# A change to a kernel

A Trainium2 kernel in raw Bass. Each change is traced through the code before it is run; then its result is given, and at the end why.

## The inputs

From the reference program:

~~~python
D_MODEL = 1024
BATCH = 1
SEQ = 512
DEPTH = 1
HG_HEADS = 4
HG_DIM = 128
HG_WIDTH = HG_HEADS * HG_DIM
HG_CHUNK = 64
AT_HEADS = 8
AT_KV_GROUPS = 2
AT_HEAD_DIM = 64
AT_WIDTH = AT_HEADS * AT_HEAD_DIM
AT_KV_WIDTH = AT_KV_GROUPS * AT_HEAD_DIM
Q_LORA = 256
IDX_HEADS = 8
IDX_DIM = 64
TOPK_MAX = 256
Q_BLOCK = 128
REL_BUCKETS = 32
REL_MAX_DIST = 128
D_FF = 4 * D_MODEL
EPS = 1e-6
IN_WIDTHS = (HG_WIDTH, HG_WIDTH, HG_WIDTH, HG_WIDTH,
             Q_LORA, AT_KV_WIDTH, AT_KV_WIDTH,
             IDX_DIM, IDX_HEADS,
             D_MODEL, D_MODEL)
IN_COLS = sum(IN_WIDTHS)
kernel_name = "hybrid_hgrn2_dsa_gated_block"
_drawn_inputs = setup_inputs
def setup_inputs(seed: int = 0) -> dict:
    key = jax.random.key(seed)
    ks = jax.random.split(key, 20)
    f32 = jnp.float32
    def w(k, shape, fan_in):
        return jax.random.normal(k, shape, f32) * (fan_in ** -0.5)
    def gain(k, shape):
        return 1.0 + 0.02 * jax.random.normal(k, shape, f32)
    return {
        "x": jax.random.normal(ks[0], (BATCH, SEQ, D_MODEL), f32),
        "attn_norm_g": gain(ks[1], (DEPTH, D_MODEL)),
        "w_in": w(ks[2], (DEPTH, D_MODEL, IN_COLS), D_MODEL),
        "hgrn_lb_logits": jax.random.normal(ks[3], (DEPTH + 1, HG_WIDTH), f32),
        "hgrn_norm_g": gain(ks[4], (DEPTH, HG_WIDTH)),
        "w_up_hgrn": w(ks[5], (DEPTH, HG_WIDTH, D_MODEL), HG_WIDTH),
        "q_norm_g": gain(ks[6], (DEPTH, Q_LORA)),
        "w_uq": w(ks[7], (DEPTH, Q_LORA, AT_WIDTH), Q_LORA),
        "w_iq": w(ks[8], (DEPTH, Q_LORA, IDX_HEADS * IDX_DIM), Q_LORA),
        "idx_k_norm_g": gain(ks[9], (DEPTH, IDX_DIM)),
        "idx_k_norm_b": 0.02 * jax.random.normal(ks[10], (DEPTH, IDX_DIM), f32),
        "rel_bias": 0.5 * jax.random.normal(ks[11], (REL_BUCKETS, AT_HEADS), f32),
        "w_up_attn": w(ks[12], (DEPTH, AT_WIDTH, D_MODEL), AT_WIDTH),
        "w_o": w(ks[13], (DEPTH, D_MODEL, D_MODEL), D_MODEL),
        "mlp_norm_g": gain(ks[14], (DEPTH, D_MODEL)),
        "w_mlp_in": w(ks[15], (DEPTH, D_MODEL, D_FF), D_MODEL),
        "w_mlp_out": w(ks[16], (DEPTH, D_FF, D_MODEL), D_FF),
        "final_norm_g": gain(ks[17], (D_MODEL,)),
    }
def setup_inputs(seed=0):
    import zlib
    import numpy as np
    out = dict(_drawn_inputs(seed))
    spreads = {}
    factors = {'hgrn_norm_g': 8.0,
     'q_norm_g': 6.429,
     'idx_k_norm_g': 6.682,
     'idx_k_norm_b': 7.197,
     'mlp_norm_g': 3.286,
     'final_norm_g': 2.863}
    for name, (base, spread) in spreads.items():
        noise = np.random.default_rng([zlib.crc32(name.encode()), seed]).standard_normal(out[name].shape)
        drawn = base * np.exp(spread * noise) if base else spread * noise
        out[name] = __import__('jax').numpy.asarray(drawn.astype(out[name].dtype))
    for name, factor in factors.items():
        out[name] = (out[name] * factor).astype(out[name].dtype)
    return out
~~~

## The kernel

This version passes the check below. Parts that the changes do not touch are left out, as marked.

~~~python
from contextlib import ExitStack
import numpy as np
import concourse.bass as bass
from concourse import mybir
F32 = mybir.dt.float32
F32R = mybir.dt.float32r
I32 = mybir.dt.int32
ALU = mybir.AluOpType
ACT = mybir.ActivationFunctionType
AX = mybir.AxisListType
P = 128
T = 512
D = 1024
NT = T // P
KD_ = D // P
HG = 4
# ... lines 17 to 19 left out
AH, DH = 8, 64
GR = 2
QL = 256
IH = 8
# ... lines 24 to 26 left out
EPS = 1e-6
# ... lines 28 to 30 left out
SLAB = 1024
SLOTS = 4
# ... lines 33 to 37 left out
NPLAN = len(PLAN)
FB = 512
NFB = F // FB
# ... lines 41 to 49 left out
TI = T - P
BT_LEN = P + WIN
def build(nc, x, slabs, vecs, consts, onehot, rel_bias, final_g, out):
    with ExitStack() as ctx:
        at = [0]
        base = 16512
        def place(name, off_kb, cols, dt=F32, rows=P):
# ... lines 57 to 60 left out
        whi = [place(f"whi{s}", 16 + 4 * s, SLAB, F32R) for s in range(SLOTS)]
        wlo = [place(f"wlo{s}", 32 + 4 * s, SLAB, F32R) for s in range(SLOTS)]
# ... lines 63 to 119 left out
        acc = {p: place(f"acc{p}", 104 + 4 * i, SLAB) for i, p in enumerate((2, 3, 6, 4, 5))}
        hf32 = place("hf32", 104, KD_ * T)
        d1 = place("d1", 145, SLAB)
# ... lines 123 to 128 left out
        fg = place("fg", 199.5, D)
# ... lines 130 to 143 left out
        mhalf = small[:, 216:220]
# ... lines 145 to 147 left out
        ssf, rsf = small[:, 234:238], small[:, 238:242]
        ssh = small[:, 255:256]
        ssg, r2y, nr2y = small[:, 242:246], small[:, 246:250], small[:, 0:4]
# ... lines 151 to 153 left out
        bank = [ctx.enter_context(nc.psum_tensor(f"bank{b}", [P, 512], F32)) for b in range(8)]
# ... lines 155 to 160 left out
        hi_done, lo_done, lod_done, slab_used = sem("hi_done"), sem("lo_done"), [sem(f"lod_done{q}") for q in range(SLOTS)], sem("slab_used")
        full = [sem(f"full{b}") for b in range(8)]
        free = [sem(f"free{b}") for b in range(8)]
        const_in, fg_in, y_in, out_done = sem("const_in"), sem("fg_in"), sem("y_in"), sem("out_done")
# ... lines 165 to 172 left out
        S = {n: sem(n) for n in names.split()}
        SQ_X, SQ_CQ, SQ_HG, SQ_Y, SQ_F = 0, NT, 2 * NT, 2 * NT + 4 * HG, 3 * NT + 4 * HG
# ... lines 175 to 319 left out
        MB2 = [uses[4 + t] + 1 for t in range(NT)]
        by_count, seen = {}, 0
        for n, (kind, j) in enumerate(PLAN):
# ... lines 323 to 326 left out
        BY_DMA = range(n_hg, n_gb + 6)
        NLO = NPLAN - len(BY_DMA) - 1
        def split_done(n):
# ... lines 330 to 333 left out
            return lo_done, n + 1 - sum(m in BY_DMA or m == 1 for m in range(n))
        def used_up(n):
# ... lines 336 to 338 left out
            return full[b], u + 1
        NST = NFB - 2
        WPB = 14
        W0 = 4 + 7
        def ring(j):
            return (NPLAN + j) % SLOTS
        UP_BANK = (3, 2, 3, 2, 3, 0, 3)
        PBANKS = ((4, 5), (6, 7), (0, 1), (2, 3), (0, 1), (2, 3), (0, 1))
        KEPT = (0, 1)
        USE_0 = [4, 4, 3, 3]
        USE_B = [4, 3, 4, 6]
        UP_OFF = (0, 0, 1, 1, 2, 0, 3)
# ... lines 351 to 357 stand in the diff
            return it * USE_B[b] + (MB + USE_0[b] + off)
        def up_use(q, it):
            return bank_use(UP_BANK[q], UP_OFF[q], it)
        def out_use(p, q, it):
            return bank_use(PBANKS[p][q], OUT_OFF[p, q], it)
        def product_full(p, q, it):
            b = PBANKS[p][q]
            return full[b], it + (MB2[b - 4] + 2) if p in KEPT else out_use(p, q, it) + 1
        def up_op(q, it):
            return it * WPB + (W0 + q + 1)
        def out_op(pos, it):
            at_ = pos if isinstance(it, int) and it < 0 else (1, 2, 3, 0, 4, 5, 6)[pos]
            return it * WPB + (W0 + 7 + at_ + 1)
        def last_op(k, it):
            return it * WPB + (W0 + 7 + k + 1)
        def raw_count(m, it):
            return it * 16 + 16 * ((NPLAN + m) // SLOTS + 2)
        def loop_blocks(eng, first, body, last):
            first()
            with eng.Fori(0, NST, 1) as it:
                body(it)
            last(NST)
# ... lines 380 to 384 left out
        def rows_hi(h):
            return slice(64 * (h % 2), 64 * (h % 2) + 64)
        def rows_lo(h):
            return slice(64 - 64 * (h % 2), 128 - 64 * (h % 2))
        def slab_view(t, s, kt):
            return t[s][:, :].rearrange("p (k c) -> p k c", k=kt)
# ... lines 391 to 425 left out
        hh3 = hh[:, :].rearrange("p (k t) -> p k t", k=4)
        hl3 = hl[:, :].rearrange("p (k t) -> p k t", k=4)
# ... lines 428 to 435 left out
        y3 = y[:, :].rearrange("p (t c) -> p t c", t=NT)
        ys3 = ys[:, :].rearrange("p (t c) -> p t c", t=NT)
# ... lines 438 to 452 left out
        out_t = out.rearrange("b (t p) d -> (b t) p d", p=P)
        block = ctx.enter_context(nc.Block())
        @block.sync
        def _(sp):
            for t in range(NT):
                if t == 2:
                    sp.dma_start(ident, consts[:, K_IDENT:K_IDENT + P]).then_inc(ident_in, 16)
                sp.dma_start(xs3[:, t, :], x_t[t]).then_inc(x_in[t], 16)
            sp.dma_start(vec[:, :], vecs).then_inc(vec_in, 16)
            def load(n):
                s = n % SLOTS
                if n >= SLOTS:
                    sp.wait_ge(*split_done(n - SLOTS))
                if n == SLOTS:
                    sp.wait_ge(S["lo1_done"], 1)
                sp.dma_start(raw[s][:, :], slabs[n]).then_inc(raw_in[s], 16)
# ... lines 469 to 473 left out
            def load_out(k, m, it):
                sp.dma_start(br[k][:, :], mlp_slab(m, it)).then_inc(br_in[k], 16)
# ... lines 476 to 479 left out
            def load_up(m, it):
                load_quarter(raw[ring(m)], m, it).then_inc(raw_in[ring(m)], 16)
            def load_sum(k, t, m, it):
                load_quarter(t, m, it).then_inc(sl_in[k], 16)
            def next_up(it):
                sp.wait_ge(lo_done, NLO + up_op(0, it))
                sp.wait_ge(us_in[3], it * 16 + 16)
                load_up(0, it + 1)
                sp.wait_ge(lo_done, NLO + up_op(1, it))
                sp.wait_ge(us_in[2], it * 16 + 16)
                load_sum(1, s1, 2, it + 1)
                sp.wait_ge(lo_done, NLO + up_op(2, it))
                sp.wait_ge(us_in[4], it * 16 + 16)
                load_sum(2, s2, 0, it + 1)
                sp.wait_ge(lo_done, NLO + up_op(3, it))
                load_sum(4, s4, 1, it + 1)
                sp.wait_ge(lo_done, NLO + up_op(4, it))
                load_up(2, it + 1)
                sp.wait_ge(lo_done, NLO + up_op(6, it))
                load_up(3, it + 1)
                load_up(1, it + 1)
            def next_out(it):
                sp.wait_ge(lo_done, NLO + out_op(2, it))
                load_out("11", 4, it + 1)
                sp.wait_ge(lo_done, NLO + out_op(5, it))
                load_out("22", 7, it + 1)
                sp.wait_ge(ds_in[4], it * 16 + 32)
                load_out("12", 6, it + 1)
                sp.wait_ge(lo_done, NLO + out_op(6, it))
# ... lines 509 to 511 left out
            sp.dma_start(cst[:, P:K_COLS], consts[:, P:K_COLS]).then_inc(const_in, 16)
            sp.dma_start(oneh[:, :], onehot).then_inc(const_in, 16)
            sp.dma_start(rb[:, :], rel_bias).then_inc(const_in, 16)
# ... lines 515 to 519 left out
            sp.wait_ge(full[b], u + 1)
            for k, m in (("12", 6), ("22", 7), ("11", 4), ("21", 5)):
                load_out(k, m, -1)
            for k, t, m in ((1, s1, 2), (2, s2, 0), (4, s4, 1)):
                load_sum(k, t, m, 0)
            for m in range(4):
                sp.wait_ge(lo_done, NLO + m + 1)
                load_up(m, 0)
            next_out(-1)
            with sp.Fori(0, NST, 1) as it:
                next_up(it)
# ... lines 531 to 543 stand in the diff
            pg = [0]
            def chain(ins):
                pg[0] += 1
                ins.then_inc(S["pool_step"], 1)
                pool.wait_ge(S["pool_step"], pg[0])
            def rsqrt_mean(dst, src, n, width):
                chain(pool.tensor_scalar(dst, src, 1.0 / width, EPS, ALU.mult, ALU.add))
                return pool.tensor_tensor(dst, dst, mhalf[:, 0:n], ALU.pow)
            chain(pool.memset(mhalf, -0.5))
            pool.memset(hA[:, :], 0.0).then_inc(S["a_zero"], 1)
            for t in range(NT):
                pool.wait_ge(S["sq_done"], SQ_X + t + 1)
                ss = ssx[:, t:t + 1]
                if t < NT - 1:
                    chain(pool.tensor_scalar(ss, ss, 1.0, EPS, ALU.mult, ALU.add))
                else:
                    pool.wait_ge(S["sqd_done"], 1)
                    chain(pool.tensor_tensor(ss, ss, ssx[:, NT:NT + 1], ALU.add))
                pool.tensor_tensor(rsx[:, t:t + 1], ss, mhalf[:, 0:1], ALU.pow).then_inc(S["rs_done"], 1)
            pool.wait_ge(lo_done, 1)
            pool.tensor_tensor(wlo[0][:, T:SLAB], raw[0][:, T:SLAB], whi[0][:, T:SLAB].bitcast(F32),
                               ALU.subtract).then_inc(S["lo1_done"], 1)
            pool.wait_ge(hi_done, 2)
            pool.tensor_tensor(wlo[1][:, :], raw[1][:, :], whi[1][:, :].bitcast(F32), ALU.subtract).then_inc(S["lo1_done"], 1)
            pool.wait_ge(lo_done, 2)
            chain(pool.memset(mskb[:, :], 1.0))
            for l in range(LEVELS):
                B, H = 2 << l, 1 << l
                m = mskb[:, 64 * l:64 * l + 64]
                chain(pool.affine_select(out=m, in_=m, compare_op=ALU.is_ge, fill=0.0, base=-H,
# ... lines 574 to 576 left out
            def do_side(s):
                if s[0] == "prep":
                    pool.wait_ge(S["sq_done"], SQ_CQ + NT)
# ... lines 580 to 593 left out
                if s[0] == "diff":
# ... lines 595 to 597 left out
                    if l >= 2:
                        b, u = BK["mul", l - 2][1]
                        pool.wait_ge(full[b], u + 1)
# ... lines 601 to 604 left out
                if s[0] == "out":
                    c = s[1]
                    pool.wait_ge(S["sq_done"], SQ_HG + HG * (c + 1))
                    rsqrt_mean(rso[:, 4 * c:4 * c + 4], sso[:, 4 * c:4 * c + 4], 4, P).then_inc(S["ro_done"], 1)
                if s[0] == "attn" and s[1] < NU:
                    u = s[1]
                    i, h = units[u]
                    if u == 0:
                        pool.wait_ge(S["bt_in"], 16)
                        b, n_ = BK["out", NT - 1][0]
                        pool.wait_ge(full[b], n_ + 1)
                    if h == 0:
                        pool.wait_ge(S["am_done"], i + 1)
                    if u >= 2:
                        b, n_ = BK["attn", u - 2][0]
                        pool.wait_ge(free[b], n_ + 1)
# ... lines 621 to 624 left out
                    pool.tensor_tensor(bm[u % 2][:, far:w], bt3[:, h, WIN - (w - far):WIN], sc_of(i)[:, far:w],
                                       ALU.add).then_inc(S["bm_done"], 1)
            def split_by_dma(n):
                if n in BY_DMA:
                    s = n % SLOTS
                    pool.wait_ge(S["neg_done"], n - BY_DMA[0] + 1)
                    pool.dma_start(wlo[s][:, :].bitcast(F32), raw[s][:, :], accum_op=ALU.add).then_inc(lod_done[s], 16)
# ... lines 632 to 635 left out
            for k in MLP_K:
                b, u = mlp_bank[k]
                pool.wait_ge(free[b], u + 1)
                pool.tensor_tensor(hf5[:, k // 4, :, k % 4, :], hTh3[:, k, :].bitcast(F32).rearrange("p (s t) -> p s t", s=2),
                                   hTl3[:, k, :].bitcast(F32).rearrange("p (s t) -> p s t", s=2),
                                   ALU.add).then_inc(S["tf_done"], 1)
            def add_into(to, of, signal):
                pool.dma_start(to[:, :], of[:, :], accum_op=ALU.add).then_inc(signal, 16)
            def sums(it):
# ... lines 645 to 647 left out
                pool.wait_ge(raw_in[ring(0)], raw_count(0, it + 1))
                pool.wait_ge(raw_in[ring(2)], raw_count(2, it + 1))
                add_into(r21, r11, us_in[3])
                pool.wait_ge(lo_done, NLO + out_op(order(it).index(0), it))
                add_into(br["12"], br["22"], ds_in[2])
                pool.wait_ge(sl_in[1], it * 16 + 32)
                pool.wait_ge(raw_in[ring(3)], raw_count(3, it + 1))
                add_into(s1, r22, us_in[1])
                pool.wait_ge(lo_done, NLO + out_op(3, it))
# ... lines 657 to 663 left out
                add_into(s4, s2, us_in[4])
            sums(-1)
            pool.wait_ge(S["sq_done"], SQ_Y + NT)
            chain(rsqrt_mean(rsy, ssy, NT, D))
            chain(pool.tensor_tensor(r2y, rsy, rsy, ALU.mult))
            pool.tensor_scalar(nr2y, r2y, -1.0, None, ALU.mult).then_inc(S["ry_done"], 1)
            for it in range(NST):
                sums(it)
            for q in range(2):
                pool.wait_ge(free[4 + q], MB2[q] + 1)
            add_into(acc[5], acc[2], S["mixa_in"])
# ... lines 675 to 692 stand in the diff
                s = n % SLOTS
                act.wait_ge(raw_in[s], 16 * (n // SLOTS + 1))
                if n >= SLOTS:
                    act.wait_ge(*used_up(n - SLOTS))
                act.copy(whi[s][:, :], raw[s][:, :]).then_inc(hi_done, 1)
            def neg(n):
                s = n % SLOTS
                if n in BY_DMA:
                    act.wait_ge(hi_done, n + 1)
                    act.activation(wlo[s][:, :], whi[s][:, :].bitcast(F32), ACT.Copy, scale=-1.0).then_inc(S["neg_done"], 1)
            def wait_full(bu):
                act.wait_ge(full[bu[0]], bu[1] + 1)
            squares = [0]
            def square(src, width, acc, scale=1.0):
                if squares[0]:
                    act.wait_ge(S["sq_done"], squares[0])
                squares[0] += 1
                act.activation((wide if width > T else junk)[:, 0:width], src, ACT.Square, scale=scale, accum_out=acc).then_inc(S["sq_done"], 1)
            for t in range(NT):
                act.wait_ge(x_in[t], 16)
                w = D if t < NT - 1 else D // 2
                square(xs3[:, t, 0:w], w, ssx[:, t:t + 1], D ** -0.5)
            hi(0)
            act.wait_ge(vec_in, 16)
            for k in range(KD_):
                act.wait_ge(full[k], 1)
                act.activation(hTh3[:, k, :], bank[k][:, :], ACT.Copy,
                               scale=vec[:, V_ATTN + k:V_ATTN + k + 1]).then_inc(S["hTh_done"], 1)
# ... lines 721 to 725 left out
            def copy_out(dst, bu, signal, **kw):
                wait_full(bu)
                act.activation(dst, bank[bu[0]][:, :], kw.pop("func", ACT.Copy), **kw).then_inc(S[signal], 1)
            def evict(n, p):
                kind, j = PLAN[n]
                last = p == PARTS - 1
                if kind == "c0" and j == 3:
                    b, u = tiles[n][p]
                    wait_full((b, u))
                    act.activation(c03[:, p, :], bank[b][:, :], ACT.Copy).then_inc(free[b], 1)
                    act.wait_ge(free[b], u + 1)
                    square(c03[:, p, 0:QL], QL, ssq[:, p:p + 1])
                if kind == "c1" and last:
                    b, u = c1_bank
                    wait_full(c1_bank)
                    act.activation(ikT[:, :], bank[b][0:DH + IH, :], ACT.Copy).then_inc(free[b], 1)
# ... lines 742 to 745 left out
                if kind in ("iq", "uq"):
                    dst, w, scale, signal = ((iqs_h, TI, 1.0, "iqh_done") if kind == "iq" else
# ... lines 748 to 752 left out
                    for h in (2 * p, 2 * p + 1):
                        act.activation(dst[h][rows_hi(h), :], bank[b][rows_hi(h), 0:w], ACT.Copy,
                                       scale=scale).then_inc(S[signal], 1)
                if kind == "hq" and last:
# ... lines 757 to 759 left out
                    act.activation(hQ[:, slot * T:(slot + 1) * T], bank[b][:, :], ACT.Copy).then_inc(free[b], 1)
                if kind == "hi" and j == 3:
                    b, u = tiles[n][p]
                    wait_full((b, u))
                    act.activation(hV3[:, p, :], bank[b][:, :], ACT.Copy).then_inc(free[b], 1)
                if kind == "hg" and j == 3:
# ... lines 766 to 769 left out
                    act.activation(hSG3[:, p, :], bank[b][:, :], ACT.Tanh, scale=0.5).then_inc(S["th_done"], 1)
                if kind == "ga" and last:
# ... lines 772 to 776 left out
                    act.activation(tha3[:, j, :], bank[b][:, :], ACT.Tanh, scale=0.5).then_inc(free[b], 1)
                if kind == "gb" and last:
                    b, u = tiles[n][0]
                    wait_full((b, u))
                    act.activation(thb3[:, j, :], bank[b][:, :], ACT.Tanh, scale=0.5).then_inc(free[b], 1)
# ... lines 782 to 788 left out
            def do_side(s):
# ... lines 790 to 807 left out
                if k == "index":
                    _, u, i, h = s
                    b, n_ = BK[s][0]
# ... lines 811 to 813 left out
                    act.activation(rel[u % 2][:, 0:W_of(i)], bank[b][:, 0:W_of(i)], ACT.Relu,
                                   scale=DH ** -0.5).then_inc(free[b], 1)
# ... lines 816 to 945 left out
            def up_full(q, it):
                act.wait_ge(full[UP_BANK[q]], up_use(q, it) + 1)
# ... lines 948 to 950 left out
            def quadrant(q, src, r, s, sign, it, n_):
# ... lines 952 to 955 left out
                else:
                    b = UP_BANK[q]
                    act.wait_ge(free[b], up_use(q, it) + 1)
                    act.activation(src[:, :], src[:, :], ACT.Relu, scale=sign).then_inc(S["relu_done"], 1)
                    act.wait_ge(S["relu_done"], it * 3 + n_)
                act.activation(a_part(s, r), two(src), ACT.Square).then_inc(S["hv_done"], 1)
            def relu(m):
                act.wait_ge(full[m], MB + 1)
# ... lines 964 to 989 left out
            def first_():
                act.wait_ge(full[7], MB2[3])
# ... lines 992 to 1017 left out
            def block_(it):
                up_part(it)
                up_full(3, it)
                hi_out(3, it)
                quadrant(3, rt[1], 0, 1, 1.0, it, 1)
                up_full(4, it)
# ... lines 1024 to 1029 left out
                up_full(6, it)
# ... lines 1031 to 1034 left out
            def last_(it):
                def w_hi(k):
                    act.wait_ge(br_in[w_last_in[k]], it * 16 + 32)
                    round_(ring(3 + k), w_last[k])
                def h_hi_(n_, r, s):
                    act.wait_ge(S["hv_done"], it * 4 + (4 + n_))
                    act.activation(hh3[:, 2 * r:2 * r + 2, 256 * s:256 * s + 256], a_part(s, r),
                                   ACT.Copy).then_inc(S["hh_done"], 1)
                up_part(it)
                quadrant(3, rt[1], 0, 1, 1.0, it, 1)
                h_hi_(1, 0, 1)
                w_hi(0)
                up_full(4, it)
                w_hi(1)
                quadrant(4, sb, 1, 1, -1.0, it, 2)
                h_hi_(2, 1, 1)
                up_full(5, it)
# ... lines 1052 to 1073 stand in the diff
                s = n % SLOTS
                dve.wait_ge(hi_done, n + 1)
                dve.tensor_tensor(wlo[s][:, :], raw[s][:, :], whi[s][:, :].bitcast(F32),
                                  ALU.subtract).then_inc(lo_done, 1)
            def wait_full(bu):
                dve.wait_ge(full[bu[0]], bu[1] + 1)
            def xn(t, of):
                dve.wait_ge(S["rs_done"], t + 1)
                dve.tensor_scalar(xs3[:, t, of], xs3[:, t, of], rsx[:, t:t + 1], None, ALU.mult).then_inc(S["xn_done"], 1)
            xn(0, slice(0, D))
            xn(1, slice(0, D))
            dve.wait_ge(x_in[3], 16)
            h_ = xs3[:, 3, D // 2:D]
            dve.tensor_tensor_reduce(rt[0][:, :], h_, h_, 1.0 / D, EPS, ALU.mult, ALU.add,
                                     ssx[:, NT:NT + 1]).then_inc(S["sqd_done"], 1)
            xn(2, slice(0, D))
            dve.wait_ge(S["sqd_done"], 1)
            xn(3, slice(0, D // 2))
            xn(3, slice(D // 2, D))
            dve.wait_ge(hi_done, 1)
            dve.tensor_tensor(wlo[0][:, 0:T], raw[0][:, 0:T], whi[0][:, 0:T].bitcast(F32), ALU.subtract).then_inc(lo_done, 1)
            dve.wait_ge(vec_in, 16)
            def lo_scaled(dst, bu, scale, hi_ap, hi_sem, val):
                dve.wait_ge(S[hi_sem], val)
                dve.scalar_tensor_tensor(out=dst, in0=bank[bu[0]][:, :], scalar=scale, in1=hi_ap.bitcast(F32),
                                         op0=ALU.mult, op1=ALU.subtract).then_inc(free[bu[0]], 1)
# ... lines 1100 to 1103 left out
            dve.tensor_scalar(ghg, vec[:, V_HG:V_HG + 4], 0.5, None, ALU.mult).then_inc(S["ghg_done"], 1)
            dve.wait_ge(S["lbs_done"], 1)
            dve.tensor_scalar(oml, lb, -1.0, 1.0, ALU.mult, ALU.add).then_inc(S["lb_done"], 1)
            lo(2)
            def evict(n, p):
                kind, j = PLAN[n]
                last = p == PARTS - 1
                if kind == "hf" and last:
# ... lines 1112 to 1115 left out
                    dve.tensor_scalar(f, f, oml[:, j:j + 1], lb[:, j:j + 1], ALU.mult, ALU.add).then_inc(S["f_done"], 1)
                    dve.wait_ge(S["f_done"], j + 1)
                    dve.tensor_scalar(k, f, -1.0, 1.0, ALU.mult, ALU.add).then_inc(S["k_done"], 1)
                if kind in ("iq", "uq"):
                    dst, w, scale, hi_sem = ((iqs_h, TI, 1.0, "iqh_done") if kind == "iq" else
# ... lines 1121 to 1123 left out
                    for h in (2 * p, 2 * p + 1):
                        ins = dve.scalar_tensor_tensor(out=dst[h][rows_lo(h), :], in0=bank[b][rows_hi(h), 0:w],
# ... lines 1126 to 1128 left out
                if kind == "hg" and j == 3:
                    b, u = tiles[n][p]
                    dve.wait_ge(S["th_done"], p + 1)
                    dve.scalar_tensor_tensor(out=hSG3[:, p, :], in0=hSG3[:, p, :], scalar=1.0, in1=bank[b][:, :],
                                             op0=ALU.add, op1=ALU.mult).then_inc(free[b], 1)
                if kind == "ua" and p % 2:
# ... lines 1135 to 1140 left out
                    dve.scalar_tensor_tensor(out=tha3[:, m, :], in0=tha3[:, m, :], scalar=1.0, in1=bank[b][:, :],
                                             op0=ALU.add, op1=ALU.mult).then_inc(free[b], 1)
                if kind == "ub" and p % 2:
# ... lines 1144 to 1149 left out
                    dve.scalar_tensor_tensor(out=thb3[:, m, :], in0=thb3[:, m, :], scalar=1.0, in1=bank[b][:, :],
                                             op0=ALU.add, op1=ALU.mult).then_inc(free[b], 1)
                if kind == "ub" and last:
                    for q, (b, u) in enumerate(tiles[n]):
                        m = 2 * j + q
                        dve.wait_ge(free[b], u + 1)
                        dve.tensor_tensor(tha3[:, m, :], tha3[:, m, :], thb3[:, m, :], ALU.add).then_inc(S["mix_done"], 1)
# ... lines 1157 to 1170 left out
            def do_side(s):
# ... lines 1172 to 1211 left out
                if k == "index":
                    _, u, i, h = s
                    b, n_ = BK[s][0]
# ... lines 1215 to 1309 left out
                if k == "use_k":
# ... lines 1311 to 1313 left out
                    dve.tensor_tensor(hK[:, :], hK[:, :], hX[1][:, :], ALU.mult).then_inc(S["kk_done"], 1)
                if k == "use_q":
                    dve.wait_ge(S["d0_done"], 1)
                    for to, of in ((slice(0, 2 * T), slice(2 * T, 4 * T)), (slice(2 * T, 4 * T), slice(0, 2 * T))):
                        ins = dve.tensor_tensor(hQ[:, to], hQ[:, to], hX[0][:, of], ALU.mult)
                    ins.then_inc(S["qd_done"], 1)
                if k == "state":
# ... lines 1321 to 1323 left out
                    for h in range(HG):
# ... lines 1325 to 1328 left out
                        else:
                            b, u = BK["out", c][0]
                            dve.wait_ge(full[b], u + 1)
                            dec = hx0_u[:, h * NT + c, C - 1:C]
                            ins = dve.scalar_tensor_tensor(out=st, in0=st, scalar=dec, in1=ps, op0=ALU.mult,
                                                           op1=ALU.add)
                    ins.then_inc(free[bs[0]], 1)
                if k == "on":
# ... lines 1337 to 1340 left out
                    for h in range(HG):
                        o = hO3[:, c, h * P:(h + 1) * P]
                        dve.scalar_tensor_tensor(out=o, in0=o, scalar=rso[:, 4 * c + h:4 * c + h + 1],
                                                 in1=hSG3[:, c, h * P:(h + 1) * P], op0=ALU.mult,
                                                 op1=ALU.mult).then_inc(S["on_done"], 1)
# ... lines 1346 to 1348 left out
                if k == "attn":
                    u = s[1]
                    bq, btp, bv = BK[s]
                    if u < NU:
# ... lines 1353 to 1358 left out
                        dve.tensor_tensor_reduce(tt[u % 3][:, 0:w], bank[bq[0]][:, 0:w], bm[u % 2][:, 0:w], -1.0,
                                                 3.4e38, ALU.add, ALU.min, nmx[:, u:u + 1]).then_inc(free[bq[0]], 1)
                    if bv is not None and units[u - 3][1] == AH - 1:
# ... lines 1362 to 1371 left out
                        dve.tensor_tensor(o_, o_, e_.unsqueeze(2).to_broadcast([P, AH, DH]),
                                          ALU.mult).then_inc(S["obn_done"], 1)
# ... lines 1374 to 1379 left out
            for n in range(NPLAN):
                first = [s for s in side[n] if s[0] in ("diff", "dput", "put") or s == ("xm", 0)]
                for s in first:
                    do_side(s)
                for p in range(PARTS):
                    if p == LO_PART[n] and n + AHEAD not in BY_DMA:
                        lo(n + AHEAD)
                    evict(n, p)
                    for s in woven[n][p]:
                        if s not in first:
                            do_side(s)
# ... lines 1391 to 1400 stand in the diff
                dve.wait_ge(hi_done, NPLAN + n_)
                dve.tensor_tensor(wlo[s][:, :], src[:, :], whi[s][:, :].bitcast(F32), ALU.subtract).then_inc(lo_done, 1)
            def lo_up(q, it):
                lo_op(up_op(q, it), ring(q), u_src[q])
            def lo_out(pos, it):
                lo_op(out_op(pos, it), ring(pos), w_src[order(it)[pos]])
            def w_sum(it):
                dve.wait_ge(br_in["12"], it * 16 + 32)
                dve.wait_ge(br_in["22"], it * 16 + 32)
                dve.tensor_tensor(d1[:, :], br["12"][:, :], br["22"][:, :], ALU.add).then_inc(S["wt_done"], 1)
            def s_sum(out_, a_, b_, op, it, hv_count=0, after=0):
# ... lines 1412 to 1416 left out
            def a_lo(pos, it):
# ... lines 1418 to 1420 left out
                if p in SIGN_OF:
                    dve.scalar_tensor_tensor(out=two(al[pos % 3]), in0=a_src[p], scalar=SIGN_OF[p], in1=hi_,
                                             op0=ALU.mult, op1=ALU.subtract).then_inc(S["al_done"], 1)
# ... lines 1424 to 1429 left out
            def t_rest(i):
                dve.wait_ge(S["thi_done"], i + 1)
                dve.scalar_tensor_tensor(out=t_lo[i], in0=t_src[i], scalar=T_SIGN[i], in1=t_hi[i].bitcast(F32),
                                         op0=ALU.mult, op1=ALU.subtract).then_inc(S["tlo_done"], 1)
            def gather(p, it):
                for q in range(2):
                    b = PBANKS[p][q]
                    dve.wait_ge(*product_full(p, q, it))
                    a_ = acc[p][:, q * T:(q + 1) * T]
# ... lines 1439 to 1442 left out
                    else:
                        dve.tensor_tensor(a_, bank[b][:, :], a_, ALU.add).then_inc(free[b], 1)
            def quadrant(q, kept, t, it):
                b = UP_BANK[q]
                dve.wait_ge(free[UP_BANK[kept]], up_use(kept, it) + 1)
                dve.wait_ge(full[b], up_use(q, it) + 1)
                dve.tensor_tensor(t[:, :], bank[b][:, :], t[:, :], ALU.add).then_inc(free[b], 1)
# ... lines 1450 to 1518 left out
            def add_quarter(t, c0, src):
                yy = y3[:, t, c0:c0 + 256]
                return dve.scalar_tensor_tensor(out=yy, in0=src[:, 0:256], scalar=r2y[:, t:t + 1], in1=yy, op0=ALU.mult,
                                                op1=ALU.add)
            def last_(it):
                def w_lo(k):
                    lo_op(last_op(k, it), ring(3 + k), w_last[k])
                def h_lo_(n_, r, s):
                    dve.wait_ge(S["hh_done"], n_)
                    at_ = (slice(None), slice(2 * r, 2 * r + 2), slice(256 * s, 256 * s + 256))
                    dve.tensor_tensor(hl3[at_], a_part(s, r), hh3[at_].bitcast(F32),
                                      ALU.subtract).then_inc(S["hl_done"], 1)
                def add_acc(r, half, t, scale, after):
                    if after:
                        dve.wait_ge(S["ymix_done"], after)
                    for q in range(2):
                        add_y(2 * r + q, half, t[:, q * T:(q + 1) * T], scale).then_inc(S["ymix_done"], 1)
                for q in range(2):
                    dve.wait_ge(free[q], out_use(6, q, NST - 1) + 1)
                    dve.wait_ge(free[2 + q], out_use(5, q, NST - 1) + 1)
                lo_up(3, it)
                dve.wait_ge(S["ry_done"], 1)
                for q in range(2):
                    dve.wait_ge(*product_full(1, q, NST - 1))
                    a_ = acc[5][:, q * T:(q + 1) * T]
                    dve.tensor_tensor(a_, bank[6 + q][:, :], a_, ALU.add).then_inc(S["mix_step"], 1)
# ... lines 1545 to 1547 left out
                for q in range(2):
                    dve.wait_ge(*product_full(0, q, NST - 1))
                    dve.tensor_tensor(d1[:, q * T:(q + 1) * T], bank[4 + q][:, :], acc[5][:, q * T:(q + 1) * T],
                                      ALU.add).then_inc(free[4 + q], 1)
                lo_up(5, it)
                lo_up(6, it)
                quadrant(3, 2, rt[1], it)
                for q in range(2):
                    dve.wait_ge(free[6 + q], MB2[2 + q] + 1)
                    dve.wait_ge(free[4 + q], MB2[q] + 1)
                add_acc(0, 0, acc[3], r2y, 0)
                quadrant(4, 1, sb, it)
                h_lo_(1, 0, 1)
                w_lo(0)
# ... lines 1562 to 1594 stand in the diff
        def _(pe):
            def wait_free(bu):
                if bu[1]:
                    pe.wait_ge(free[bu[0]], bu[1])
            def three(dst, lh, ll, rh, rl, start, stop):
                pe.matmul(dst, lh, rh, start=start, stop=False)
                pe.matmul(dst, lh, rl, start=False, stop=False)
                return pe.matmul(dst, ll, rh, start=False, stop=stop)
            def transposes(dst_bu, srcs):
                wait_free(dst_bu)
                for q, src in enumerate(srcs):
                    last = pe.transpose(bank[dst_bu[0]][:, q * P:(q + 1) * P], src, ident)
                last.then_inc(full[dst_bu[0]], 1)
            pe.wait_ge(ident_in, 16)
            for t in range(NT):
                pe.wait_ge(S["xn_done"], t + 1)
                for k in range(KD_):
# ... lines 1612 to 1614 left out
                    if t == NT - 1:
                        ins.then_inc(full[k], 1)
            def token_part(n, t, hi_, lo_, ts, k0, first, last):
                s = n % SLOTS
                wh, wl = slab_view(whi, s, 2), slab_view(wlo, s, 2)
                b, u = ts[t]
                for kk in range(2):
                    st, sp_ = first and kk == 0, last and kk == 1
                    if st:
                        wait_free((b, u))
                    k = k0 + kk
                    ins = three(bank[b][:, :], hi_[:, k, t * P:(t + 1) * P], lo_[:, k, t * P:(t + 1) * P],
                                wh[:, kk, :], wl[:, kk, :], st, sp_)
                if last:
                    ins.then_inc(full[b], 1)
                return ins
            def feature_part(bu, k0, hi_, lo_, wh, wl, kt, c0, split_of=None, t0=0, rounded=None):
# ... lines 1632 to 1643 left out
                if k0 + 2 == kt:
                    ins.then_inc(full[b], 1)
            def mms(n, p):
# ... lines 1647 to 1654 left out
                elif kind == "c1":
# ... lines 1656 to 1658 left out
                    wh = whi[s][:, 0:KD_ * (DH + IH)].rearrange("p (k c) -> p k c", k=KD_)
                    wl = wlo[s][:, 0:KD_ * (DH + IH)].rearrange("p (k c) -> p k c", k=KD_)
# ... lines 1661 to 1663 left out
                    if p == PARTS - 1:
                        ins.then_inc(full[b], 1)
# ... lines 1666 to 1685 left out
            def do_side(s):
# ... lines 1687 to 1711 left out
                if k == "index":
                    _, u, i, h = s
                    b, n_ = BK[s][0]
# ... lines 1715 to 1790 left out
                if k == "attn":
# ... lines 1792 to 1812 left out
                    if bv is not None:
# ... lines 1814 to 1826 left out
                        ins.then_inc(S["pv_done"] if v < NU - 1 else full[7], 1)
# ... lines 1828 to 1838 left out
            for t in range(NT):
                b, u = tiles[n_wo + 7][t]
                pe.wait_ge(free[b], u + 1)
                for k in MLP_K[0:5]:
                    ins = pe.transpose(bank[k][:, t * P:(t + 1) * P], y3[:, t, k * P:(k + 1) * P], ident)
                    if t == NT - 1:
                        ins.then_inc(full[k], 1)
            for k in MLP_K[5:8]:
                transposes(mlp_bank[k], [y3[:, t, k * P:(k + 1) * P] for t in range(NT)])
            def hidden(m):
                s = ring(m)
                wh, wl = slab_view(whi, s, KD_), slab_view(wlo, s, KD_)
                pe.wait_ge(lo_done, NLO + m + 1)
# ... lines 1852 to 1857 left out
                ins.then_inc(full[m], 1)
            def up_product(q, it):
                s, b = ring(q), UP_BANK[q]
                wh, wl = slab_view(whi, s, 8), slab_view(wlo, s, 8)
                pe.wait_ge(lo_done, NLO + up_op(q, it))
# ... lines 1863 to 1866 left out
                for m in range(2):
                    dst = bank[b][:, m * 256:(m + 1) * 256]
                    for k in range(4):
                        pe.matmul(dst, wh[:, 4 * m + k, :], h_hi[q][:, k, :], start=m + k == 0 and not onto, stop=False,
                                  skip_group_check=True)
                        pe.matmul(dst, wl[:, 4 * m + k, :], h_hi[q][:, k, :], start=False, stop=False, skip_group_check=True)
                        ins = pe.matmul(dst, wh[:, 4 * m + k, :], h_lo[q][:, k, :], start=False, stop=k == 3,
                                        skip_group_check=True)
                ins.then_inc(full[b], 1)
            def out_product(pos, it, begin, end):
                p, s = order(it)[pos], ring(pos)
                wh, wl = slab_view(whi, s, 2), slab_view(wlo, s, 2)
                kept = p in KEPT
                pe.wait_ge(lo_done, NLO + out_op(pos, it))
                pe.wait_ge(S["al_done"], it * 7 + (7 + pos + 1))
                for q in range(2):
# ... lines 1883 to 1885 left out
                    elif begin:
                        pe.wait_ge(free[b], MB2[b - 4])
                    for kk in range(2):
                        ins = three(bank[b][:, :], two(ah[pos % 3])[:, kk, q * P:(q + 1) * P],
                                    two(al[pos % 3])[:, kk, q * P:(q + 1) * P], wh[:, kk, :], wl[:, kk, :],
                                    (begin or not kept) and kk == 0, (end or not kept) and kk == 1)
                    ins.then_inc(full[b], 1)
            def block_(it, end=False):
                for q in range(7):
                    up_product(q, it)
                for pos in range(7):
                    out_product(pos, it, False, end)
# ... lines 1898 to 1930 stand in the diff
                out_product(pos, -1, True, False)
            with pe.Fori(0, NST - 1, 1) as it:
                block_(it)
            block_(NST - 1, end=True)
            last_(NST)
def constants():
    p = np.arange(P)
    k = np.zeros((P, K_COLS), np.float32)
    k[:, K_IDENT:K_IDENT + P] = np.eye(P)
    for l in range(LEVELS):
# ... lines 1941 to 1955 left out
def kernel(x, attn_norm_g, w_in, hgrn_lb_logits, hgrn_norm_g, w_up_hgrn, q_norm_g, w_uq, w_iq, idx_k_norm_g,
# ... lines 1957 to 1965 left out
    widths = (HGW, HGW, HGW, HGW, QL, GR * DH, GR * DH, DH, IH, D, D)
# ... lines 1967 to 1991 left out
    def cols(v):
# ... lines 1993 to 2006 left out
~~~

## The check

Each version is built for the chip and then run in the instruction-level simulator with its race detector on. The run must end, and the outputs must be finite and agree with the reference within bounds. A version can fail by a data race, a semaphore race, a deadlock, NaN or inf, wrong values, a read of memory that it has not written, or a refusal by the build. The simulator fills memory that was never written with NaN and refuses most reads of bytes that still belong to an earlier tile.

## Change 1, to the kernel above

~~~diff
--- before.py
+++ after.py
@@ -351,7 +351,7 @@
         OUT_OFF = {(2, 0): 1, (2, 1): 0, (4, 0): 2, (4, 1): 1, (6, 0): 3, (6, 1): 2,
                    (3, 0): 2, (3, 1): 4, (5, 0): 3, (5, 1): 5}
         LAST_OFF = (1, 0, 2, 4)
-        FIRST_HALF = (2, 3, 0, 1)
+        TILE_ORDER = (2, 3, 0, 1)
         def order(it):
             return (1, 2, 0, 3, 4, 5, 6) if isinstance(it, int) and it < 0 else tuple(range(7))
         def bank_use(b, off, it):
@@ -531,13 +531,14 @@
                 next_out(it)
             sp.wait_ge(lo_done, NLO + up_op(2, NST))
             sp.dma_start(fg[:, :], final_g.partition_broadcast(P)).then_inc(fg_in, 16)
-            for t in range(NT - 1):
-                sp.wait_ge(S["fin_done"], t + 1)
+            for i, t in enumerate(TILE_ORDER[:-1]):
+                sp.wait_ge(S["fin_done"], i + 1)
                 sp.dma_start(out_t[t], ys3[:, t, :]).then_inc(out_done, 16)
+            t = TILE_ORDER[-1]
             sp.wait_ge(S["act_fin"], 1)
-            sp.dma_start(out_t[NT - 1][:, 0:512], ys3[:, NT - 1, 0:512]).then_inc(out_done, 16)
+            sp.dma_start(out_t[t][:, 0:512], ys3[:, t, 0:512]).then_inc(out_done, 16)
             sp.wait_ge(S["fin_done"], NT)
-            sp.dma_start(out_t[NT - 1][:, 512:D], ys3[:, NT - 1, 512:D]).then_inc(out_done, 16)
+            sp.dma_start(out_t[t][:, 512:D], ys3[:, t, 512:D]).then_inc(out_done, 16)
             sp.wait_ge(out_done, 16 * (NT + 1))
         @block.gpsimd
         def _(pool):
@@ -675,18 +676,16 @@
             pool.wait_ge(S["mixa_in"], 16)
             add_into(acc[2], d1, S["mixb_in"])
             add_into(acc[6], acc[5], S["mixc_in"])
-            for n_, t in enumerate(FIRST_HALF):
-                pool.wait_ge(S["sq_done"], SQ_F + n_ + 1)
+            for i, t in enumerate(TILE_ORDER):
                 c = slice(t, t + 1)
-                pool.tensor_scalar(ssf[:, c], ssf[:, c], 1.0, EPS, ALU.mult, ALU.add).then_inc(S["fe_done"], 1)
-            pool.wait_ge(S["fe_done"], NT)
-            for t in range(NT + 1):
-                pool.wait_ge(S["sq_done"], SQ_F + NT + t + 1)
-                c = slice(min(t, NT - 1), min(t, NT - 1) + 1)
-                part = ssg[:, c] if t < NT else ssh
-                chain(pool.tensor_tensor(ssf[:, c], part, ssf[:, c], ALU.add))
-                if t != NT - 1:
-                    pool.tensor_tensor(rsf[:, c], ssf[:, c], mhalf[:, 0:1], ALU.pow).then_inc(S["rf_done"], 1)
+                pool.wait_ge(S["sq_done"], SQ_F + 2 * i + 1)
+                chain(pool.tensor_scalar(ssf[:, c], ssf[:, c], 1.0, EPS, ALU.mult, ALU.add))
+                pool.wait_ge(S["sq_done"], SQ_F + 2 * i + 2)
+                chain(pool.tensor_tensor(ssf[:, c], ssg[:, c], ssf[:, c], ALU.add))
+                if i == NT - 1:
+                    pool.wait_ge(S["sq_done"], SQ_F + 2 * i + 3)
+                    chain(pool.tensor_tensor(ssf[:, c], ssh, ssf[:, c], ALU.add))
+                pool.tensor_tensor(rsf[:, c], ssf[:, c], mhalf[:, 0:1], ALU.pow).then_inc(S["rf_done"], 1)
         @block.scalar
         def _(act):
             def hi(n):
@@ -1052,22 +1051,24 @@
                 w_hi(2)
                 quadrant(5, rt[0], 0, 0, 1.0, it, 3)
                 h_hi_(3, 0, 0)
+                up_full(6, it)
+                w_hi(3)
                 quadrant(6, rt[1], 1, 0, -1.0, it, 0)
                 h_hi_(4, 1, 0)
-                w_hi(3)
             loop_blocks(act, first_, block_, last_)
-            for t in FIRST_HALF:
+            for i, t in enumerate(TILE_ORDER):
                 act.wait_ge(free[4 + t], MB2[t] + 2)
                 square(y3[:, t, 0:512], 512, ssf[:, t:t + 1], D ** -0.5)
-            for t in range(NT):
+                w = 512 if i < NT - 1 else 256
                 act.wait_ge(free[t], bank_use(t, LAST_OFF[t], NST) + 1)
-                w = 512 if t < NT - 1 else 256
                 square(y3[:, t, 512:512 + w], w, ssg[:, t:t + 1], D ** -0.5)
-            act.wait_ge(free[4], MB2[0] + 3)
-            square(y3[:, NT - 1, 768:D], 256, ssh, D ** -0.5)
+            b = 4 + TILE_ORDER[0]
+            act.wait_ge(free[b], MB2[TILE_ORDER[0]] + 3)
+            square(y3[:, TILE_ORDER[-1], 768:D], 256, ssh, D ** -0.5)
             act.wait_ge(S["rf_done"], NT)
             act.wait_ge(S["z_done"], 1)
-            act.activation(ys3[:, NT - 1, 0:512], z[:, :], ACT.Copy, scale=rsf[:, NT - 1:NT]).then_inc(S["act_fin"], 1)
+            c = slice(TILE_ORDER[-1], TILE_ORDER[-1] + 1)
+            act.activation(ys3[:, TILE_ORDER[-1], 0:512], z[:, :], ACT.Copy, scale=rsf[:, c]).then_inc(S["act_fin"], 1)
         @block.vector
         def _(dve):
             def lo(n):
@@ -1391,10 +1392,11 @@
             for q, k in enumerate(MLP_K):
                 lo_scaled(hTl3[:, k, :], mlp_bank[k], vec[:, V_MLP + k:V_MLP + k + 1], hTh3[:, k, :], "hTh_done",
                           KD_ + q + 1)
-            def final(t):
+            def final(i):
+                t = TILE_ORDER[i]
                 c = slice(t, t + 1)
-                dve.wait_ge(S["rf_done"], t + 1)
-                o = slice(512, D) if t == NT - 1 else slice(0, D)
+                dve.wait_ge(S["rf_done"], i + 1)
+                o = slice(512, D) if i == NT - 1 else slice(0, D)
                 dve.scalar_tensor_tensor(out=ys3[:, t, o], in0=y3[:, t, o], scalar=rsf[:, c], in1=fg[:, o],
                                          op0=ALU.mult, op1=ALU.mult).then_inc(S["fin_done"], 1)
             def lo_op(n_, s, src):
@@ -1562,33 +1564,35 @@
                 w_lo(1)
                 quadrant(5, 0, rt[0], it)
                 h_lo_(2, 1, 1)
-                add_acc(0, 1, d1, nr2y, 0)
+                w_lo(2)
                 h_lo_(3, 0, 0)
-                w_lo(2)
-                h_lo_(4, 1, 0)
                 w_lo(3)
                 dve.wait_ge(S["mixb_in"], 16)
                 add_acc(1, 1, acc[2], nr2y, 0)
+                h_lo_(4, 1, 0)
                 dve.wait_ge(S["mixc_in"], 16)
                 add_acc(1, 0, acc[6], r2y, 0)
-                add_acc(0, 1, acc[4], nr2y, 4)
-                dve.wait_ge(S["ymix_done"], 10)
-                for t in FIRST_HALF:
+                add_acc(0, 1, d1, nr2y, 0)
+                dve.wait_ge(S["ymix_done"], 8)
+                dve.wait_ge(fg_in, 16)
+                for i, t in enumerate(TILE_ORDER):
+                    if i == 1:
+                        add_acc(0, 1, acc[4], nr2y, 8)
+                        dve.wait_ge(S["ymix_done"], 10)
                     dve.wait_ge(full[4 + t], MB2[t] + NST + 2)
                     add_y(t, 0, bank[4 + t][:, :]).then_inc(free[4 + t], 1)
-                dve.wait_ge(fg_in, 16)
-                dve.wait_ge(free[4 + NT - 1], MB2[NT - 1] + 2)
-                dve.tensor_tensor(z[:, :], y3[:, NT - 1, 0:512], fg[:, 0:512], ALU.mult).then_inc(S["z_done"], 1)
-                for t in range(NT):
+                    if i:
+                        final(i - 1)
                     dve.wait_ge(full[t], bank_use(t, LAST_OFF[t], it) + 1)
-                    if t < NT - 1:
+                    if i < NT - 1:
                         add_y(t, 1, bank[t][:, :]).then_inc(free[t], 1)
                     else:
+                        dve.wait_ge(free[4 + t], MB2[t] + 2)
+                        dve.tensor_tensor(z[:, :], y3[:, t, 0:512], fg[:, 0:512], ALU.mult).then_inc(S["z_done"], 1)
                         add_quarter(t, 512, bank[t]).then_inc(free[t], 1)
-                        dve.wait_ge(full[4], MB2[0] + NST + 3)
-                        add_quarter(t, 768, bank[4]).then_inc(free[4], 1)
-                    if t:
-                        final(t - 1)
+                        b = 4 + TILE_ORDER[0]
+                        dve.wait_ge(full[b], MB2[TILE_ORDER[0]] + NST + 3)
+                        add_quarter(t, 768, bank[b]).then_inc(free[b], 1)
             loop_blocks(dve, first_, block_, last_)
             final(NT - 1)
         @block.tensor
@@ -1898,33 +1902,24 @@
             def last_(it):
                 for q in range(7):
                     up_product(q, it)
-                for ff, ts, n_ in ((0, (2, 3), 1), (1, (2, 3), 2), (0, (0, 1), 3), (1, (0, 1), 4)):
-                    s = ring(3 + ff)
-                    wh, wl = slab_view(whi, s, 2), slab_view(wlo, s, 2)
-                    pe.wait_ge(lo_done, NLO + last_op(ff, it))
-                    pe.wait_ge(S["hl_done"], n_)
-                    for t in ts:
-                        if ff == 0:
-                            pe.wait_ge(free[4 + t], MB2[t] + 1)
-                        for kk in range(2):
-                            k = 2 * ff + kk
-                            ins = three(bank[4 + t][:, :], hh3[:, k, t * P:(t + 1) * P], hl3[:, k, t * P:(t + 1) * P],
-                                        wh[:, kk, :], wl[:, kk, :], ff == 0 and kk == 0, k == 3)
-                        if ff == 1:
-                            ins.then_inc(full[4 + t], 1)
-                pe.wait_ge(lo_done, NLO + last_op(3, it))
-                pe.wait_ge(free[4], MB2[0] + 2)
-                for t in range(NT + 1):
-                    b, r = (t, t) if t < NT else (4, NT - 1)
-                    cols = slice(0, 512) if t < NT - 1 else slice(256 * (t - NT + 1), 256 * (t - NT + 2))
-                    if t < NT:
-                        pe.wait_ge(free[t], bank_use(t, LAST_OFF[t], it))
-                    for k in range(4):
-                        v = ring(5 + k // 2)
-                        wh, wl = slab_view(whi, v, 2), slab_view(wlo, v, 2)
-                        ins = three(bank[b][:, 0:cols.stop - cols.start], hh3[:, k, r * P:(r + 1) * P],
-                                    hl3[:, k, r * P:(r + 1) * P], wh[:, k % 2, cols], wl[:, k % 2, cols], k == 0, k == 3)
-                    ins.then_inc(full[b], 1)
+                pe.wait_ge(lo_done, NLO + last_op(1, it))
+                for i, t in enumerate(TILE_ORDER):
+                    pe.wait_ge(S["hl_done"], 2 if i < 2 else 4)
+                    pe.wait_ge(free[4 + t], MB2[t] + 1)
+                    pe.wait_ge(free[t], bank_use(t, LAST_OFF[t], it))
+                    pieces = [(4 + t, 3, slice(0, 512)), (t, 5, slice(0, 512))]
+                    if i == NT - 1:
+                        pe.wait_ge(free[4 + TILE_ORDER[0]], MB2[TILE_ORDER[0]] + 2)
+                        pieces = [pieces[0], (t, 5, slice(0, 256)), (4 + TILE_ORDER[0], 5, slice(256, 512))]
+                    for n_, (b, w0, cols) in enumerate(pieces):
+                        if i == 0 and n_ == 1:
+                            pe.wait_ge(lo_done, NLO + last_op(3, it))
+                        for k in range(4):
+                            v = ring(w0 + k // 2)
+                            wh, wl = slab_view(whi, v, 2), slab_view(wlo, v, 2)
+                            ins = three(bank[b][:, 0:cols.stop - cols.start], hh3[:, k, t * P:(t + 1) * P],
+                                        hl3[:, k, t * P:(t + 1) * P], wh[:, k % 2, cols], wl[:, k % 2, cols], k == 0, k == 3)
+                        ins.then_inc(full[b], 1)
             for m in range(4):
                 hidden(m)
             for pos in range(7):
~~~

### Trace

1. The diff, hunk by hunk.
   - `FIRST_HALF` becomes `TILE_ORDER = (2, 3, 0, 1)`.
   - SP: output DMAs follow that order. The split tile is now tile 1, and `fin_done`, `act_fin` and `out_done` are touched.
   - Pool: sums and `pow` run per tile in order on `ssf`, `ssg`, `ssh`, `rsf`. `fe_done` goes and the `sq_done` thresholds change.
   - ACT: `up_full(6)` and `w_hi(3)` move ahead of `quadrant(6)`. Squares become interleaved, and the spare bank is 6.
   - DVE: `final(i)` maps through `TILE_ORDER`. In `last_`, `w_lo`, `h_lo_` and `add_acc` are reordered, and both halves are done per tile.
   - PE: `last_` does both output halves per tile, on banks 4+t and t, with bank 6 for the last quarter.

2. Does `w_hi(3)` overwrite weights still in use? It writes `whi[ring(6)]`, the slot up product 6 reads. The new `up_full(6, it)` before it waits `full[3] >= up_use(6, it) + 1`, which PE increments on the last matmul of that product. It also waits `br_in` at `it*16 + 32`. DVE's `w_lo(3)` waits for `hi_done`, which follows that wait, so `wlo[ring(6)]` is protected too. Closed.

3. Can the ACT/DVE reorder lock?
   - DVE order: `w_lo(1)`, `quadrant(5)`, `h_lo_(2)`, `w_lo(2)`, `h_lo_(3)`, `w_lo(3)`, mixb, `add_acc(1,1)`, `h_lo_(4)`.
   - ACT order: `w_hi(2)`, `quadrant(5)`, `h_hi_(3)`, `up_full(6)`, `w_hi(3)`, `quadrant(6)`, `h_hi_(4)`.
   - `w_lo(2)` needs an ACT step standing before `quadrant(5)`. `h_lo_(3)` needs ACT's `quadrant(5)`, whose `free[0]` DVE has already given.
   - Up product 6 needs `lo_up(6)` and bank 3 freed by DVE's `quadrant(4)`, both earlier.
   - The first lines of ACT's `quadrant` are left out. Its call and its place ahead of `h_hi_(4)` stay, and nothing printed makes it depend on a later DVE step. No cycle.

4. `ymix_done`. `add_acc(0,0)` gives 2, `(1,1)` 4, `(1,0)` 6, `(0,1,d1)` 8. The second `(0,1,acc[4])` waits 8, so both earlier writes to y tiles 0 and 1, half 1, are complete. It raises the count to 10. At i=0, tile 2's halves 0 and 1 need `(1,0)` and `(1,1)`, covered by the wait for 8. At i=2, tile 0 comes after the wait for 10 made at i=1. `acc[2]` and `acc[6]` still have their `mixb_in` and `mixc_in` waits. `d1` is only read by pool's DMA, so a second reader is harmless.

5. PE first trip, i=0, t=2. It waits `last_op(1)` for slots `ring(3)` and `ring(4)`, and `hl_done >= 2`. `h_lo_(1,0,1)` covers k 0-1 and `h_lo_(2,1,1)` covers k 2-3, both tokens 256 to 511. Tile 2 is 256 to 383, tile 3 is 384 to 511. Bank 6 accumulates k=0..3 from `ring(3 + k//2)`, the old pairing. Bank 2 starts after `last_op(3)`, using `ring(5)` and `ring(6)`. DVE reaches `w_lo(3)` without waiting on these banks, so no lock.

6. Are the banks free? i=0: `free[6] >= MB2[2]+1` and `free[2] >= bank_use(2,2,it)`, the latter after up products 1 and 3 (offsets 0 and 1). i=1: bank 3 has offset 4 after up products 0, 2, 4, 6, and its release does not depend on PE going further. i=2: bank 0 has offset 1 after product 5, and `hl_done >= 4` covers tokens 0-255. i=3: bank 1 has offset 0. The Trainium skill's PSUM page requires software to order engines sharing a bank and quadrant. Here each PE rewrite follows the consumer's completion increment.

7. Last trip, i=3, t=1. Bank 5 receives half 0, bank 1 columns 0:256, bank 6 columns 256:512. The bank 6 rewrite waits `free[6] >= MB2[2]+2`, given at DVE i=0. Kept products end at `full = MB2 + NST + 1`, the first tail group gives +2 and the quarter gives +3. DVE waits exactly `MB2[2]+NST+3` and writes y columns 768:D. ACT waits `free[6] >= MB2[2]+3`. Indices and counts agree.

8. Squares. `SQ_F` is 28 and ACT makes two per tile plus one. Pool at i=0 waits 29 and 30, at i=1 31 and 32, at i=3 35, 36 and 37. The total is nine increments from one engine, and `square` waits on its predecessor before reusing `junk`. Each pool dependence on `ssf` goes through `chain`, including the one before `pow`. Tile 1 gets `ssf + EPS + ssg + ssh`, summing widths 512, 256, 256. `fe_done` has no printed waiter left.

9. Does DVE's `final(i-1)` lock? At i=1, `final(0)` waits `rf_done >= 1`, which needs squares of tile 2 after `free[6]` and `free[2]`, both given at i=0. At i=3, `final(2)` waits 3, all from tile 0. `final(NT-1)` after the loop waits 4 and writes tile 1 columns 512:D. The y writes it reads are ordered through free, square, pool and `rf_done`.

10. Fused half. `z` multiplies y tile 1 half 0 after `free[5] >= MB2[1]+2` and `fg_in`. ACT scales `z` by `rsf[:, 1:2]` into `ys3[:, 1, 0:512]` after `z_done` and `rf_done >= 4`. SP sends that half after `act_fin`, and the other after `fin_done >= 4`. Tiles 2, 3, 0 go at `fin_done` 1, 2, 3. `out_done` collects five DMAs, 80, matching `16 * (NT + 1)`.

11. Could earlier writes of `ys` hit live bytes? Its placement is left out. `final(0)` now comes while PE may still read `ring(3)` and `ring(4)`, which it previously could not. In the old order, `final(0)` already ran while `hh`, `hl`, `ring(5)` and `ring(6)` were being read, so those do not share its bytes. All `acc` and `d1` reads are over: `ymix_done` 10 precedes it. Only an alias with `ring(3)` or `ring(4)` alone would hurt, and no printed line shows one.

12. The riskiest new access is the write to `whi[ring(6)]`, closed by `up_full(6, it)`; next is the bank 6 reuse, closed by `free[6] >= MB2[2]+2`. Unseen placement of `ys` leaves some doubt. The forecast is a pass.

Verdict before the run: it passes the check (chance of passing: 86 in 100).

### Result

The version passed the check. It also gave the right result on a Trainium2 chip.

## Why change 1 passed

A near version failed with a data race:

~~~text
RaceCondition: Single-core race (core 0)
WRITE(whi1_54) without proper synchronization with prior op READ(whi1_54) which is PE instruction #3684, but this WRITE is only synchronized with PE instructions through #3681.
Prior Instruction I-6579 :  PE Matmult out=[dt.float32@bank3_set:[[512, 128], [1, 256]]] in=[dt.float32r@hTl_62_set+256:[[4096, 128], [1, 256]], dt.float32r@whi1_54_set:[[1024, 128], [1, 128]]] start_tensor_calc=False stop_tensor_calc=False tile_size=(128, 128) tile_position=(0, 0) 
Current Instruction I-1888 : ACT TensorCopy wait:S[br_in22]>=128 out=[dt.float32r@whi1_54_set:[[1024, 128], [1, 1024]]] in=[dt.float32@br22_126_set:[[1024, 128], [1, 1024]]]  update:S[hi_done]++1
~~~

From that version to this one:

~~~diff
--- before.py
+++ after.py
@@ -1050,7 +1050,8 @@
                 up_full(5, it)
                 w_hi(2)
-                w_hi(3)
                 quadrant(5, rt[0], 0, 0, 1.0, it, 3)
                 h_hi_(3, 0, 0)
+                up_full(6, it)
+                w_hi(3)
                 quadrant(6, rt[1], 1, 0, -1.0, it, 0)
                 h_hi_(4, 1, 0)
@@ -1565,6 +1566,6 @@
                 h_lo_(2, 1, 1)
                 w_lo(2)
+                h_lo_(3, 0, 0)
                 w_lo(3)
-                h_lo_(3, 0, 0)
                 dve.wait_ge(S["mixb_in"], 16)
                 add_acc(1, 1, acc[2], nr2y, 0)
~~~

The easiest break was `w_hi(3)`, moved ahead of `quadrant(6)`. It rounds new output weights into `whi[ring(6)]`, the slot that up product 6 reads. `up_full(6, it)` just before it waits for `full[3] >= up_use(6, it) + 1`, which PE reaches only on that product's last matmul. `w_lo(3)` waits for the `hi_done` that follows, so `wlo[ring(6)]` is covered too.

The near version called `w_hi(3)` after only `up_full(5, it)`. Its message fits exactly:

- The ACT write to `whi1_54` waits `S[br_in22]>=128`, which is `it * 16 + 32` at `it` = 6.
- PE is known only through #3681, while the unprotected read is #3684.
- That read writes bank 3 with moving operand `hTl_62_set`, which fits the third matmul of product 6. #3681 is then likely the last matmul of product 5.

A `br_in` wait shows that the source arrived, not that the destination slot was released. This rule comes from the code and the message. The `h_lo_(3, 0, 0)` move is not needed to explain the message. In the kernel before the change `w_hi(3)` stood after `quadrant(6)`, whose deciding branch is left out. The near version on a chip: not run.

The trace in hindsight. The forecast was right. Step 2 decided it, naming the slot, its reader and the wait that the near version lacked.

Step 9 is false in "final(2) waits 3, all from tile 0": the three `rf_done` increments come one each from tiles 2, 3 and 0.

Step 11 is right that the old `final(0)` already ran while `hh`, `hl`, `ring(5)` and `ring(6)` were being read, but that call wrote tile 0, while the new `final(0)` writes tile 2. The old write of tile 2 followed `full[4]` of the last quarter, after all PE reads. The inference that the bytes are not shared therefore fails, and with it "Only an alias with `ring(3)` or `ring(4)` alone would hurt": an alias of tile 2 of `ys` with `hh`, `hl`, `ring(5)` or `ring(6)` was not ruled out either.

Steps 3 and 6 rested on left-out `quadrant` lines, and step 11 on the left-out `ys` placement. The passing run settles the lock doubts and shows no `ys` alias that raced in the simulator.

To carry over. When a refill of a shared weight slot is moved earlier on its engine, check that a wait for the slot's last reader still precedes it, on that engine or on the one whose signal it waits for; a wait for the incoming data does not by itself release the slot.
